# A change to a kernel

A Trainium2 kernel in Tile. Each change is traced through the code before it is run; then its result is given, and at the end why.

## The inputs

From the reference program:

~~~python
D_MODEL = 1024
BATCH = 1
SEQ = 512
DEPTH = 1
ATTN_HEADS = 8
ATTN_KV_HEADS = 2
ATTN_GROUP = ATTN_HEADS // ATTN_KV_HEADS
ATTN_HEAD_DIM = 64
ATTN_WIDTH = ATTN_HEADS * ATTN_HEAD_DIM
KV_WIDTH = ATTN_KV_HEADS * ATTN_HEAD_DIM
WINDOW = 128
ATTN_BLOCK = 128
HGRN_HEADS = 4
HGRN_DK = 128
HGRN_DV = 128
HGRN_WIDTH = HGRN_HEADS * HGRN_DK
HGRN_V_WIDTH = HGRN_HEADS * HGRN_DV
HGRN_CHUNK = 32
N_BRANCHES = 2
IN_WIDTH = ATTN_WIDTH + 2 * KV_WIDTH + 2 * HGRN_WIDTH + 2 * HGRN_V_WIDTH + N_BRANCHES * D_MODEL
PEER_HEADS = 8
PEER_N_KEYS = 128
PEER_N_EXPERTS = PEER_N_KEYS * PEER_N_KEYS
PEER_KEY_DIM = 128
PEER_TOPK = 16
PEER_TOKEN_BLOCK = 128
EPS = 1e-6
MASK_VALUE = -1e30
kernel_name = "hybrid_swa_hgrn2_peer_gated_block"
_drawn_inputs = setup_inputs
def setup_inputs(seed: int = 0) -> dict:
    key = jax.random.key(seed)
    ks = jax.random.split(key, 16)
    f32 = jnp.float32
    n = jax.random.normal
    return {
        "x": n(ks[0], (BATCH, SEQ, D_MODEL), f32),
        "norm_mix_g": 1.0 + 0.02 * n(ks[1], (DEPTH, D_MODEL), f32),
        "w_in": n(ks[2], (DEPTH, D_MODEL, IN_WIDTH), f32) * D_MODEL ** -0.5,
        "attn_sinks": n(ks[3], (DEPTH, ATTN_HEADS), f32),
        "hgrn_lb_logits": 0.1 * n(ks[4], (DEPTH + 1, HGRN_WIDTH), f32),
        "hgrn_norm_g": 1.0 + 0.02 * n(ks[5], (DEPTH, HGRN_DV), f32),
        "w_attn_proj": n(ks[6], (DEPTH, ATTN_WIDTH, D_MODEL), f32) * ATTN_WIDTH ** -0.5,
        "w_hgrn_proj": n(ks[7], (DEPTH, HGRN_V_WIDTH, D_MODEL), f32) * HGRN_V_WIDTH ** -0.5,
        "w_out": n(ks[8], (DEPTH, D_MODEL, D_MODEL), f32) * D_MODEL ** -0.5,
        "norm_ffn_g": 1.0 + 0.02 * n(ks[9], (DEPTH, D_MODEL), f32),
        "w_peer_q": n(ks[10], (DEPTH, D_MODEL, PEER_HEADS * 2 * PEER_KEY_DIM), f32) * D_MODEL ** -0.5,
        "peer_keys": n(ks[11], (DEPTH, 2, PEER_HEADS, PEER_N_KEYS, PEER_KEY_DIM), f32) * PEER_KEY_DIM ** -0.5,
        "peer_u": n(ks[12], (DEPTH, PEER_N_EXPERTS, D_MODEL), f32) * D_MODEL ** -0.5,
        "peer_v": n(ks[13], (DEPTH, PEER_N_EXPERTS, D_MODEL), f32) * PEER_HEADS ** -0.5,
        "norm_final_g": 1.0 + 0.02 * n(ks[14], (D_MODEL,), f32),
    }
def setup_inputs(seed=0):
    import zlib
    import numpy as np
    out = dict(_drawn_inputs(seed))
    spreads = {}
    factors = {'hgrn_lb_logits': 4.489, 'hgrn_norm_g': 3.296, 'norm_final_g': 8.269, 'norm_ffn_g': 3.128}
    for name, (base, spread) in spreads.items():
        noise = np.random.default_rng([zlib.crc32(name.encode()), seed]).standard_normal(out[name].shape)
        drawn = base * np.exp(spread * noise) if base else spread * noise
        out[name] = __import__('jax').numpy.asarray(drawn.astype(out[name].dtype))
    for name, factor in factors.items():
        out[name] = (out[name] * factor).astype(out[name].dtype)
    return out
~~~

## The kernel

This version passes the check below. Parts that the changes do not touch are left out, as marked.

~~~python
import numpy as np
import concourse.bass as bass
from concourse import mybir
from concourse.act_sets import SETS
F32 = mybir.dt.float32
F32R = mybir.dt.float32r
F16 = mybir.dt.float16
I32 = mybir.dt.int32
U32 = mybir.dt.uint32
AF = mybir.ActivationFunctionType
OP = mybir.AluOpType
AX = mybir.AxisListType
PSUM = bass.MemoryType.PSUM
DRAM = bass.MemoryType.DRAM
P = 128
D = 1024
KD = D // P
S = 512
NB = S // P
AH, AKV, AG, HD = 8, 2, 4, 64
HH = 4
CH = 32
PH, TK = 8, 16
NE = 128
X = 32
XR = P // X
XG = P // XR
T0 = P + X
DT = S - T0
DB = NB - 1
EPS = 1e-6
EXP_LN_SET = [s.name for s in SETS].index("natural_log_exp_and_others")
RND = 1.5 * 2.0 ** 23
EQB = 1
GS = 4096.0
GC = 4
TG = 16
QT = 4
OT = 8
LOOK = 26
LATE = 17
S4 = 3
HB = 2
VPRE = 2
GLAG = 3
GB = 4
TAILC = 2
HELD = 5
LASTU = 2
EARLY = 16
UEND = 116
TL = 2
F1 = 1.5
def host(inp):
    g = {k: np.asarray(v) for k, v in inp.items()}
    A = np.ascontiguousarray
    w = g["w_in"][0]
    o = np.cumsum([0, 512, 128, 128, 512, 512, 512, 512, 1024, 1024])
    aq, ak, av, hq, hf, hi, hg, ga, gh = [w[:, o[i]:o[i + 1]] for i in range(9)]
    aq = aq.reshape(D, AKV, AG, HD).transpose(0, 2, 1, 3).reshape(D, 512)
    def fm(m):
        return m.reshape(KD, P, m.shape[1] // P, P).transpose(2, 1, 0, 3)
    def tm(m):
        return m.reshape(KD // 2, 2, P, m.shape[1]).transpose(0, 2, 1, 3)
    wa = g["w_attn_proj"][0].reshape(AKV, AG, HD, D).transpose(1, 0, 2, 3).reshape(AG, P, KD, P)
    wh = g["w_hgrn_proj"][0].reshape(HH, P, KD, P)
    wo = g["w_out"][0]
    u = g["peer_u"][0]
    v = g["peer_v"][0]
    i = np.arange(P)
    same = (i[:, None] // CH) == (i[None, :] // CH)
    tri = (same & (i[:, None] <= i[None, :])).astype(np.float32)
    later = (same & (i[:, None] > i[None, :])).astype(np.float32)
    dist = (i[:, None] + P) - np.arange(2 * P)[None, :]
    ok = (dist >= 0) & (dist < P)
    dist = np.where(ok, dist, 1e36).astype(np.float32)
    const = np.concatenate(
        [np.eye(P, dtype=np.float32), tri, later, dist,
         np.full((P, P), 1.0 / P, np.float32),
         np.broadcast_to(np.repeat(np.arange(TK, dtype=np.float32), NB), (P, TK * NB)),
         np.broadcast_to(np.repeat(np.arange(P, dtype=np.float32), QT), (P, P * QT)),
         (i[:, None] % X == i[None, :X]).astype(np.float32)], 1)
    return {
        "x": A(g["x"][0]),
        "xt": A(g["x"][0].T.reshape(KD, P, S)),
        "gmix": A(g["norm_mix_g"][0].reshape(KD, P).T),
        "gffn": A(g["norm_ffn_g"]),
        "gfin": A(g["norm_final_g"].reshape(1, D)),
        "lb": A(g["hgrn_lb_logits"].reshape(1, 2, 512)),
        "sinks": A(g["attn_sinks"]),
        "ghg": A(g["hgrn_norm_g"].reshape(P, 1)),
        "wfm": A(np.concatenate([fm(hq), fm(aq), fm(ak), fm(av), fm(hg),
                                 np.stack([fm(ga), fm(gh)], 1).reshape(16, P, KD, P)])),
        "wtm": A(np.stack([tm(hf), tm(hi)])),
        "wmg": A(np.concatenate([wa, wh]).transpose(2, 1, 0, 3)),
        "wout": A(np.stack([tm(wo[:, :512]), tm(wo[:, 512:])])),
        "wq": A(fm(g["w_peer_q"][0])),
        "keys": A(g["peer_keys"][0].transpose(1, 0, 3, 2).reshape(2 * PH, P, NE)),
# ... lines 99 to 104 left out
def layer(nc, tc, a, out, probe=None, upto=99):
    probe = probe or (lambda *x: None)
    V, ACT, PE, POOL, SP = nc.vector, nc.scalar, nc.tensor, nc.gpsimd, nc.sync
    from contextlib import ExitStack
    es = ExitStack()
    oc = es.enter_context(tc.tile_pool(name="oc", bufs=1))
    cur = {}
    dr = es.enter_context(tc.tile_pool(name="dr", bufs=1, space=DRAM))
    uid = [0]
    def nm(s):
        uid[0] += 1
        return f"{s}_{uid[0]}"
    def bank(shape=(P, 512), tag="m"):
        pool, bufs = cur["ps"]
        return pool.tile(list(shape), F32, tag=tag, bufs=bufs[tag], name=nm("b"))
    def s4(shape, dt=F32):
        return oc.tile(list(shape), dt, tag="s4", bufs=S4, name=nm("s4"))
    def e8(shape, dt=F32):
        return oc.tile(list(shape), dt, tag="e8", bufs=3, name=nm("e8"))
    def hi_of(dst, src):
        ACT.activation(dst, src, AF.Copy)
    def lo_of(dst, src, hi):
        V.tensor_tensor(dst, src, hi.bitcast(F32), op=OP.subtract)
    def wload(src, shape, parts=1, eng=None):
        raw = s4(shape)
        n = shape[1] // parts
        for i in range(parts):
            m = slice(i * n, (i + 1) * n)
            cur["dma"] = SP.dma_start(raw[:, m], src[:, m])
        return wsplit(raw, shape, parts, eng)
    def wsplit(raw, shape, parts=1, eng=None):
        hi = oc.tile(list(shape), F32R, tag="hi", bufs=HB, name=nm("hi"))
        lo = oc.tile(list(shape), F32R, tag="lo", bufs=HB, name=nm("lo"))
        n = shape[1] // parts
        for i in range(parts):
            m = slice(i * n, (i + 1) * n)
            hi_of(hi[:, m], raw[:, m])
            (eng or V).tensor_tensor(lo[:, m], raw[:, m], hi[:, m].bitcast(F32), op=OP.subtract)
        return hi, lo
    ident = oc.tile([P, P], F32, name="ident")
    ghg = oc.tile([P, 1], F32, name="ghg")
    h20 = oc.tile([P, D], F32, name="h20")
    epst = oc.tile([P, 1], F32, name="epst")
    V.memset(epst, EPS)
    def rstd_of(src, scr, n=D):
        ss = oc.tile([P, 1], F32, tag="ss", bufs=8, name=nm("ss"))
        ACT.activation(scr, src, AF.Square, accum_out=ss)
        r = oc.tile([P, 1], F32, tag="ss", bufs=8, name=nm("rs"))
        ACT.activation(r, ss, AF.Ln, bias=epst, scale=1.0 / n)
        ACT.activation(r, r, AF.Exp, scale=-0.5)
        return r
    def exp_ln_set():
        i = mybir.InstLoadActFuncSet(name=nc.get_next_instruction_name(), ins=[], outs=[], act_func_set_id=EXP_LN_SET)
        return tc.keep_in_program_order(ACT.add_instruction(i)).ins
    def big(shape, dt):
        return oc.tile(list(shape), dt, tag="hT", bufs=2, name=nm("hT"))
    NPT = DT // TG
    zX = dr.tile([X, D], F32, name="zX")
    Gd = dr.tile([NE // GC, P, NPT, GC * TG], F32, name="Gd")
    with tc.tile_pool(name="front", bufs=1) as fr, tc.tile_pool(name="psf", bufs=1, space=PSUM) as psf:
        cur["ps"] = psf, {"p": 4, "m": 4}
        def s2(shape=(P, 512), dt=F32):
            return fr.tile(list(shape), dt, tag="s2", bufs=22, name=nm("s2"))
        def t2(shape=(P, 512), dt=F32):
            return fr.tile(list(shape), dt, tag="t2", bufs=11, name=nm("t2"))
        def gt(shape=(P, 512), dt=F32):
            return fr.tile(list(shape), dt, tag="g", bufs=20, name=nm("g"))
        gm = fr.tile([P, KD], F32, name="gm")
        ones = fr.tile([P, P], F32, name="ones")
        tri = fr.tile([P, P], F32, name="tri")
        later = fr.tile([P, P], F32, name="later")
        dist = fr.tile([P, 2 * P], F32, name="dist")
        sink = fr.tile([P, AH], F32, name="sink")
        hh_, hl_ = big([P, KD, S], F32R), big([P, KD, S], F32R)
        sumsq = fr.tile([P, S], F32, name="sumsq")
# ... lines 180 to 192 left out
        rs = fr.tile([P, S], F32, name="rs")
        rc = fr.tile([P, NB], F32, name="rc")
        def rms():
            rb = bank()
            PE.matmul(rb, ones, sumsq, start=True, stop=True)
            cb = bank((P, NB))
            for n in range(NB):
                PE.matmul(cb[:, n:n + 1], sumsq[:, n * P:(n + 1) * P], ones[:, 0:1], start=True, stop=True)
            for r, b in ((rc, cb), (rs, rb)):
                ACT.activation(r, b, AF.Ln, bias=epst, scale=P / D)
                ACT.activation(r, r, AF.Exp, scale=-0.5)
        def proj_tm(j):
            bs = [bank(tag="p") for _ in range(NB)]
            for kk in range(KD // 2):
                if j == 0:
                    tokens(2 * kk)
                wh, wl = wload(a["wtm"][j, kk], [P, 2, 512], 2 if j == 0 and kk == 0 else 1)
                if j == 0:
                    tokens(2 * kk + 1)
                if j == 0 and kk == 3:
                    with tc.issue_after(ld):
                        rms()
                for k2 in range(2):
                    k = 2 * kk + k2
                    for n in range(NB):
                        t = slice(n * P, (n + 1) * P)
                        PE.matmul(bs[n], hh_[:, k, t], wh[:, k2, :], start=k == 0, stop=False)
                        PE.matmul(bs[n], hl_[:, k, t], wh[:, k2, :], start=False, stop=False)
                        PE.matmul(bs[n], hh_[:, k, t], wl[:, k2, :], start=False, stop=k == KD - 1)
            return bs
        def mm3(b, wh, wl, rh, rl, ks, start, stop):
            for i, k in enumerate(ks):
                PE.matmul(b, wh[:, k, :], rh(i), start=start and i == 0, stop=False)
                PE.matmul(b, wh[:, k, :], rl(i), start=False, stop=False)
            for i, k in enumerate(ks):
                PE.matmul(b, wl[:, k, :], rh(i), start=False, stop=stop and i == len(ks) - 1)
        def proj_fm(ct):
            wh, wl = wload(a["wfm"][ct], [P, KD, P])
            b = bank(tag="p")
            mm3(b, wh, wl, lambda i: hh_[:, i, :], lambda i: hl_[:, i, :], range(KD), True, True)
            return b
        ktm, logf = [], []
        POOL.dma_start(gm, a["gmix"])
        POOL.dma_start(ones, a["const"][:, 5 * P:6 * P])
        ld = exp_ln_set()
        fb = proj_tm(0)
        lg = t2()
        lg1 = t2()
        ACT.dma_start(lg, a["lb"][:, 0, :].to_broadcast([P, 512]))
        ACT.dma_start(lg1, a["lb"][:, 1, :].to_broadcast([P, 512]))
        ACT.dma_start(ident, a["const"][:, 0:P])
        ACT.dma_start(tri, a["const"][:, P:2 * P])
        ACT.dma_start(later, a["const"][:, 2 * P:3 * P])
        ACT.dma_start(dist, a["const"][:, 3 * P:5 * P])
        ACT.dma_start(sink, a["sinks"].to_broadcast([P, AH]))
        ACT.dma_start(ghg, a["ghg"])
        trim = fr.tile([P, P], I32, name="trim")
        V.tensor_copy(trim, tri)
        mx = t2()
        V.tensor_tensor(mx, lg, lg1, op=OP.max)
        V.tensor_tensor(lg, lg, mx, op=OP.subtract)
        V.tensor_tensor(lg1, lg1, mx, op=OP.subtract)
# ... lines 255 to 257 left out
        V.tensor_tensor(lg1, lg, lg1, op=OP.add)
        V.reciprocal(mx, lg1)
        lb = gt()
        V.tensor_tensor(lb, lg, mx, op=OP.mult)
# ... lines 262 to 299 left out
        for i in range(2):
            z = fr.tile([P, HH, P], F32, name=f"am{i}")
# ... lines 302 to 306 left out
        for n in range(NB):
# ... lines 308 to 354 left out
            so = fr.tile([P, HH], F32, tag="sm", bufs=12, name=nm("so"))
# ... lines 356 to 373 left out
        V.tensor_tensor(kf, proj_fm(8), rs, op=OP.mult)
        vf = t2()
        V.tensor_tensor(vf, proj_fm(9), rs, op=OP.mult)
# ... lines 377 to 383 left out
        for n in range(NB):
            K = P if n == 0 else 2 * P
            k0 = 0 if n == 0 else (n - 1) * P
            hpb = 512 // K
            mx = fr.tile([P, AH], F32, tag="sm", bufs=12, name=nm("mx"))
# ... lines 389 to 402 left out
            sk = fr.tile([P, AH], F32, tag="sm", bufs=12, name=nm("sk"))
# ... lines 404 to 407 left out
            sm = fr.tile([P, AH], F32, tag="sm", bufs=12, name=nm("sm"))
# ... lines 409 to 448 left out
        oh, ol = [], []
# ... lines 450 to 496 left out
        xs_ = dr.tile([NB, P, D], F32, name="x2s")
        ld = exp_ln_set()
        gb = []
        for hf in range(2):
            gb.append(gt())
            SP.dma_start(gb[hf], a["gffn"][:, hf * 512:(hf + 1) * 512].to_broadcast([P, 512]))
        def norm2(n):
            s2_ = oc.tile([P, 2], F32, tag="s2_", bufs=4, name=nm("s2_"))
# ... lines 505 to 509 left out
            r = oc.tile([P, 1], F32, tag="ss", bufs=8, name=nm("rs"))
# ... lines 511 to 519 left out
        def turn(n, h2):
            t = slice(n * P, (n + 1) * P)
            for hf in range(2):
                b = bank((P, 4, P))
                for k in range(4):
                    PE.transpose(b[:, k, :], h2[hf][:, k * P:(k + 1) * P], ident)
                hi_of(zh[:, 4 * hf:4 * hf + 4, t], b)
                lo_of(zl[:, 4 * hf:4 * hf + 4, t], b, zh[:, 4 * hf:4 * hf + 4, t])
# ... lines 528 to 562 left out
    with tc.tile_pool(name="peer", bufs=1) as pp, tc.tile_pool(name="psp", bufs=1, space=PSUM) as psp, ExitStack() as ps:
# ... lines 564 to 566 left out
        KEEP = LOOK + LATE + E8S
        extra = [e8([P, 5, DT]) for _ in range(2)]
        extra = [t[:, i] for t in extra for i in range(5)]
        def gel_tile(c):
            i = c % KEEP
            if i < LOOK:
                return pp.tile([P, DT], F32, tag="gel", bufs=LOOK, name=nm("gel"))
            if i < LOOK + LATE:
                return cur["gel2"].tile([P, DT], F32, tag="gel2", bufs=LATE, name=nm("gel"))
            return extra[i - LOOK - LATE]
# ... lines 577 to 592 left out
        def act_chunk(c):
            for _ in act_pieces(c):
                pass
        todo = iter(range(NE))
        nu = [0]
        def fill(n):
            for _ in range(n):
                c = next(todo, None)
                if c is not None:
                    act_chunk(c)
                    nu[0] += 1
        work = []
        def piece(limit):
            while len(work) < 2 and nu[0] < limit:
                work.append(act_pieces(next(todo), True))
                next(work[-1])
                nu[0] += 1
            if work and next(work[0], 0) == 0:
                work.pop(0)
        gta = pp.tile([P, NB, PH * TK], F32, name="gta")
        i12 = pp.tile([P, 2, NB, PH * TK], F32, name="i12")
        iok = pp.tile([P, P, QT], F16, name="iok")
        axt = e8([P, 2, D])
        class Sparse:
            def __init__(self, n, w):
                self.n, self.w = n, w
                self.idx = pp.tile([P, w], I32, name=f"idx{n}")
                self.gate = gta[:, 0, :] if n == 0 else pp.tile([P, w], F32, name=f"gate{n}")
                self.act = pp.tile([P, w], F32, name=f"act{n}")
                self.wt = pp.tile([P, w], F32, name=f"wt{n}")
                self.ax = axt[:, n, :]
        sp0, sp1 = Sparse(0, PH * TK), Sparse(1, XG)
        idxt = pp.tile([P, PH * TK], I32, name="idxt")
        steps = [(sp0, "un", j) for j in range(sp0.w)] + [(sp1, "un", j) for j in range(sp1.w)] \
            + [(sp1, "v", j) for j in range(sp1.w)] + [(sp0, "v", j) for j in range(sp0.w)]
        NS = len(steps)
        gq = []
        def gather(i):
            b, src, j = steps[i]
            t = cur["ga"].tile([P, D], F32, tag="ga", bufs=GB, name=nm("ga"))
            tc.keep_in_program_order(POOL.indirect_dma_start(
                out=t, out_offset=None, in_=a[src], in_offset=bass.IndirectOffsetOnAxis(ap=b.idx[:, j:j + 1], axis=0)))
            gq.append(t)
        def sparse(i):
            t = gq.pop(0)
            b, src, j = steps[i]
            if src == "un":
                V.scalar_tensor_tensor(t, t, 1.0, h20, op0=OP.mult, op1=OP.mult, accum_out=b.act[:, j:j + 1])
                if j == b.w - 1:
                    ACT.activation(b.act, b.act, AF.Gelu)
                    V.tensor_tensor(b.wt, b.act, b.gate, op=OP.mult)
                    if b is sp0:
                        for r in range(XR):
                            POOL.dma_start(h20[r * X:(r + 1) * X, :], zX)
            elif j == 0:
                V.tensor_scalar(b.ax, t, b.wt[:, j:j + 1], None, op0=OP.mult)
            else:
                V.scalar_tensor_tensor(b.ax, t, b.wt[:, j:j + 1], b.ax, op0=OP.mult, op1=OP.add)
        nga, nsp = [0], [0]
        def pace(goal, after):
            while nga[0] < min(goal, NS):
                gather(nga[0])
                nga[0] += 1
                if nga[0] > GLAG:
                    with tc.issue_after(after):
                        sparse(nsp[0])
                    nsp[0] += 1
        with tc.tile_pool(name="win", bufs=1) as wp:
            iota = wp.tile([P, TK, NB], F16, name="iota")
            io32 = wp.tile([P, TK, NB], F32, name="io32")
            SP.dma_start(io32, a["const"][:, 6 * P:6 * P + TK * NB].rearrange("p (a n) -> p a n", n=NB))
            V.tensor_copy(iota, io32)
            iok32 = wp.tile([P, P, QT], F32, name="iok32")
            SP.dma_start(iok32, a["const"][:, 6 * P + TK * NB:6 * P + TK * NB + P * QT].rearrange("p (i t) -> p i t", t=QT))
            V.tensor_copy(iok, iok32)
            def w16(shape, dt, tag, bufs=2):
                return wp.tile(list(shape), dt, tag=tag, bufs=bufs, name=nm(tag))
            NK = (P, NB, TK)
            def route(h, tv, ti):
                hs = slice(h * TK, (h + 1) * TK)
                v1, v2 = tv[:, 0], tv[:, 1]
                cand = w16((P, NB, 64), F32, "cand")
                V.tensor_tensor(cand[:, :, 0:16], v1[:, :, 0:1].to_broadcast([P, NB, 16]), v2, op=OP.add)
                V.tensor_tensor(cand[:, :, 16:40].rearrange("p h (a b) -> p h a b", a=3),
                                v1[:, :, 1:4].unsqueeze(3).to_broadcast([P, NB, 3, 8]),
                                v2[:, :, 0:8].unsqueeze(2).to_broadcast([P, NB, 3, 8]), op=OP.add)
                V.tensor_tensor(cand[:, :, 40:56].rearrange("p h (a b) -> p h a b", a=4),
                                v1[:, :, 4:8].unsqueeze(3).to_broadcast([P, NB, 4, 4]),
                                v2[:, :, 0:4].unsqueeze(2).to_broadcast([P, NB, 4, 4]), op=OP.add)
                V.tensor_tensor(cand[:, :, 56:64], v1[:, :, 8:16],
                                v2[:, :, 0:1].to_broadcast([P, NB, 8]), op=OP.add)
                best = w16(NK, F32, "best")
                pos = w16(NK, U32, "pos")
                for n in range(NB):
                    c2 = w16((P, 64), F32, "c2")
                    V.max(best[:, n, 0:8], cand[:, n, :])
                    V.max_index(pos[:, n, 0:8], best[:, n, 0:8], cand[:, n, :])
                    V.match_replace(out=c2, in_to_replace=best[:, n, 0:8], in_values=cand[:, n, :],
                                    imm_value=-3.0e38)
                    V.max(best[:, n, 8:16], c2)
                    V.max_index(pos[:, n, 8:16], best[:, n, 8:16], c2)
                gate = gta[:, :, hs]
                ge = w16(NK, F32, "ge")
                nb_ = w16((P, NB), F32, "nb")
                V.tensor_scalar(nb_, best[:, :, 0], -1.0, None, op0=OP.mult)
                sm = w16((P, NB), F32, "gsm")
                for n in range(NB):
                    ACT.activation(ge[:, n], best[:, n], AF.Exp, bias=nb_[:, n:n + 1], accum_out=sm[:, n:n + 1])
                V.reciprocal(sm, sm)
                for n in range(NB):
                    ACT.activation(gate[:, n], ge[:, n], AF.Copy, scale=sm[:, n:n + 1])
                k16 = w16((P, 2, TK, NB), F16, "k16")
                for w in range(2):
                    ACT.activation(k16[:, w].rearrange("p a n -> p n a"), ti[:, w], AF.Copy)
                pf = w16(NK, F32, "pf")
                ACT.activation(pf, pos, AF.Copy)
                x8 = w16(NK, F32, "x8")
                ACT.activation(x8, pos, AF.Copy, scale=0.125, bias=-0.4375)
                x4 = w16(NK, F32, "x4")
                ACT.activation(x4, pos, AF.Copy, scale=0.25, bias=-0.375)
                yield
                af = w16(NK, F32, "af")
                tf = w16(NK, F32, "tf")
                V.tensor_scalar(tf, pf, RND - 48.0, RND, op0=OP.add, op1=OP.max)
                V.scalar_tensor_tensor(tf, x8, RND - 1.0, tf, op0=OP.add, op1=OP.max)
                V.scalar_tensor_tensor(tf, x4, RND - 6.0, tf, op0=OP.add, op1=OP.max)
                ACT.activation(af, tf, AF.Copy, bias=-RND)
                st = w16(NK, F32, "st")
                V.tensor_scalar(st, af, 8.0, 8.0, op0=OP.mult, op1=OP.add)
                V.scalar_tensor_tensor(st, af, 16.0, st, op0=OP.mult, op1=OP.min)
                V.tensor_scalar(tf, af, 4.0, 24.0, op0=OP.mult, op1=OP.add)
                V.tensor_tensor(st, st, tf, op=OP.min)
                V.scalar_tensor_tensor(st, af, 48.0, st, op0=OP.add, op1=OP.min)
                r16 = w16((P, 2, TK, NB), F16, "r16")
                ACT.activation(r16[:, 0].rearrange("p k n -> p n k"), af, AF.Copy)
                V.tensor_tensor(r16[:, 1].rearrange("p k n -> p n k"), pf, st, op=OP.subtract)
                shape = [P, 2 * TK, TK, NB]
                eq = w16(shape, F16, "eq", EQB)
                V.tensor_tensor(eq, iota.unsqueeze(1).to_broadcast(shape),
                                r16.rearrange("p w k n -> p (w k) n").unsqueeze(2).to_broadcast(shape),
                                op=OP.is_equal)
                e4 = eq.rearrange("p (w k) a n -> p w k (a n)", w=2)
                V.tensor_tensor(e4, e4, k16.rearrange("p w a n -> p w (a n)").unsqueeze(2)
                                .to_broadcast([P, 2, TK, TK * NB]), op=OP.mult)
                for m_ in (8, 4, 2):
                    V.tensor_tensor(eq[:, :, 0:m_, :], eq[:, :, 0:m_, :], eq[:, :, m_:2 * m_, :], op=OP.add)
                V.tensor_tensor(i12[:, :, :, hs].rearrange("p w n k -> p w k n"),
                                eq[:, :, 0, :].rearrange("p (w k) n -> p w k n", w=2),
                                eq[:, :, 1, :].rearrange("p (w k) n -> p w k n", w=2), op=OP.add)
            tv = ti = None
            routing = iter(())
            for hp in range(2 * PH):
                h, p_ = divmod(hp, 2)
                if p_ == 0:
                    tv = w16((P, 2, NB, TK), F32, "tv", 3)
                    ti = w16((P, 2, NB, TK), U32, "ti", 3)
                ky = wp.tile([P, NE], F32, tag="ky", bufs=3, name=nm("ky"))
                SP.dma_start(ky, a["keys"][hp])
                if hp == 0:
                    q = q0
                else:
                    wh, wl = wload(a["wq"][hp], [P, KD, P])
                    b = bank()
                    mm3(b, wh, wl, lambda k: zh[:, k, :], lambda k: zl[:, k, :], range(KD), True, True)
                    q = wp.tile([P, S], F32, tag="qp", bufs=2, name=nm("qp"))
                    ACT.activation(q, b, AF.Copy)
                sb = bank((P, NB, NE))
                for n in range(NB):
                    PE.matmul(sb[:, n, :], q[:, n * P:(n + 1) * P], ky, start=True, stop=True)
                fill(int(F1 * (hp + 1)) - int(F1 * hp))
                next(routing, None)
                for n in range(NB):
                    sc = sb[:, n, :]
                    v_, i_ = tv[:, p_, n, :], ti[:, p_, n, :]
                    m = wp.tile([P, NE], F32, tag="mr", bufs=4, name=nm("mr"))
                    V.max(v_[:, 0:8], sc)
                    V.max_index(i_[:, 0:8], v_[:, 0:8], sc)
                    V.match_replace(out=m, in_to_replace=v_[:, 0:8], in_values=sc, imm_value=-3.0e38)
                    V.max(v_[:, 8:16], m)
                    V.max_index(i_[:, 8:16], v_[:, 8:16], m)
                if p_ == 1:
                    routing = route(h, tv, ti)
            for _ in routing:
                pass
            for n, dst in ((0, sp0.idx), (1, idxt)):
                e = w16((P, PH * TK), F32, "e")
                V.scalar_tensor_tensor(e, i12[:, 0, n, :], float(NE), i12[:, 1, n, :], op0=OP.mult, op1=OP.add)
                ACT.activation(dst, e, AF.Copy)
            for r in range(XR):
                p_, c_ = slice(r * X, (r + 1) * X), slice(r * XG, (r + 1) * XG)
                SP.dma_start(sp1.idx[p_, :], idxt[0:X, c_])
                SP.dma_start(sp1.gate[p_, :], gta[0:X, 1, c_])
        cur["ga"] = ps.enter_context(tc.tile_pool(name="gap", bufs=1, reuse_waits="tile"))
        cur["gel2"] = ps.enter_context(tc.tile_pool(name="gel2", bufs=1, reuse_waits="tile"))
        with tc.tile_pool(name="gb", bufs=1, reuse_waits="tile") as gp:
            iT = gp.tile([P, 2, DT], F16, name="iT")
            gs = gp.tile([P, DT], F32, name="gs")
            g16 = gp.tile([P, 2, DT], F16, name="g16")
            fill(2)
            for n in range(1, NB):
                f = X if n == 1 else 0
                t = slice((n - 1) * P - X + f, n * P - X)
                b = bank((P, 4, P))
                for w in range(2):
                    PE.transpose(b[:, w, :], i12[:, w, n, :], ident)
                PE.transpose(b[:, 2, :], gta[:, n, :], ident)
                ACT.activation(iT[:, :, t], b[:, 0:2, f:], AF.Copy)
                ACT.activation(gs[:, t], b[:, 2, f:], AF.Copy, scale=GS)
                V.tensor_copy(g16[:, 0, t], gs[:, t])
                V.tensor_tensor(g16[:, 1, t], gs[:, t], g16[:, 0, t], op=OP.subtract)
            NQ = OT // QT
            shape = [P, NQ, P, QT]
            for s_ in range(NPT):
                G_ = gp.tile([P, NE, TG], F32, tag="G", bufs=2, name=nm("G"))
                for o in range(TG // OT):
                    t = slice(s_ * TG + o * OT, s_ * TG + (o + 1) * OT)
                    def row(x):
                        return x.rearrange("p (q t) -> p q t", t=QT).unsqueeze(2).to_broadcast(shape)
                    ioq = iok.unsqueeze(1).to_broadcast(shape)
                    oh = gp.tile([P, 3, NQ, P, QT], F16, tag="oh", bufs=2, name=nm("oh"))
                    V.tensor_tensor(oh[:, 0], ioq, row(iT[:, 0, t]), op=OP.is_equal)
                    V.tensor_tensor(oh[:, 2], ioq, row(iT[:, 1, t]), op=OP.is_equal)
                    V.tensor_tensor(oh[:, 1], oh[:, 2], row(g16[:, 0, t]), op=OP.mult)
                    last = V.tensor_tensor(oh[:, 2], oh[:, 2], row(g16[:, 1, t]), op=OP.mult)
                    for q in range(NQ):
                        b = bank((P, QT, P))
                        for i in range(QT):
                            for w in range(2):
                                lastg = tc.keep_in_program_order(PE.matmul(b[:, i, :], oh[:, 0, q, :, i], oh[:, 1 + w, q, :, i], start=w == 0, stop=w == 1))
                        m = o * OT + q * QT
                        ACT.activation(G_[:, :, m:m + QT].rearrange("p c t -> p t c"), b, AF.Copy)
                        piece(KEEP - HELD)
                ACT.dma_start(Gd.rearrange("g p s f -> s p g f")[s_], G_.rearrange("p (g c) t -> p g (c t)", c=GC))
                pace((s_ + 1) // 3, last.ins)
        late = ps.enter_context(tc.tile_pool(name="late", bufs=1, reuse_waits="tile"))
        cur["late"] = late
        acc = [[bank() for _ in range(2)] for _ in range(DB)]
        fold = late.tile([P, X], F32, name="fold")
        SP.dma_start(fold, a["const"][:, 6 * P + TK * NB + P * QT:])
        vraw = {}
        def v_load(c):
            if c < NE:
                vraw[c] = late.tile([P, D], F32, tag="vr", bufs=2, name=nm("vr"))
                SP.dma_start(vraw[c], a["vc"][c])
        gts = {}
        def g_load(g):
            if g < NE // GC:
                gts[g] = late.tile([P, NPT, GC * TG], F32, tag="gt", bufs=2, name=nm("gt"))
                return SP.dma_start(gts[g], Gd[g])
        with tc.issue_after(lastg.ins):
            fill(KEEP - nu[0] - LASTU)
        for c in range(VPRE):
            v_load(c)
        g0 = g_load(0)
        pace(EARLY, last.ins)
        with tc.issue_after(lastg.ins), tc.issue_after(g0.ins):
            fill(LASTU)
        def scale_of(ss, n):
            r = oc.tile([P, 1], F32, tag="ss", bufs=8, name=nm("rs"))
            with tc.issue_after(ld):
                ACT.activation(r[0:n, :], ss, AF.Ln, bias=epst[0:n, :], scale=1.0 / D)
                ACT.activation(r[0:n, :], r[0:n, :], AF.Exp, scale=-0.5)
            return r[0:n, :]
        def final_rows(y, add, t, n):
            s2_ = oc.tile([P, 2], F32, tag="s2_", bufs=4, name=nm("s2_"))
            sq = s4([P, D])
            for hf in range(2):
                d = slice(hf * 512, (hf + 1) * 512)
                V.tensor_tensor(y[:, d], y[:, d], add[hf], op=OP.add)
                ACT.activation(sq[0:n, d], y[:, d], AF.Square, accum_out=s2_[0:n, hf:hf + 1])
            ss = oc.tile([P, 1], F32, tag="ss", bufs=8, name=nm("rs"))
            V.tensor_tensor(ss[0:n, :], s2_[0:n, 0:1], s2_[0:n, 1:2], op=OP.add)
            r = scale_of(ss[0:n, :], n)
            for hf in range(2):
                d = slice(hf * 512, (hf + 1) * 512)
                V.scalar_tensor_tensor(y[:, d], y[:, d], r, gf[0:n, d], op0=OP.mult, op1=OP.mult)
                (SP, ACT)[hf].dma_start(out[t:t + n, d], y[:, d])
        todo_u = NE - nu[0]
        nu0 = nu[0]
        ready = []
        for c in range(NE):
            if c % GC == 0:
                g_load(c // GC + 1)
            gtile = gts[c // GC][:, :, (c % GC) * TG:(c % GC + 1) * TG]
            v_load(c + VPRE)
            vh, vl = wsplit(vraw.pop(c), [P, D])
            w = late.tile([P, DT], F32, tag="w", bufs=2, name=nm("w"))
            V.scalar_tensor_tensor(w.rearrange("p (s t) -> p s t", t=TG), gel.pop(c).rearrange("p (s t) -> p s t", t=TG),
                                   1.0 / GS, gtile, op0=OP.mult, op1=OP.mult)
            whi = late.tile([P, DT], F32R, tag="whi", bufs=2, name=nm("whi"))
            hi_of(whi, w)
            wlo = late.tile([P, DT], F32R, tag="wlo", bufs=2, name=nm("wlo"))
            last = V.tensor_tensor(wlo, w, whi.bitcast(F32), op=OP.subtract)
            ready.append((c, whi, wlo, vh, vl))
            if c < NE - TL or c == NE - 1:
                for tb in range(DB):
                    t = slice(tb * P, min(tb * P + P, DT))
                    m = t.stop - t.start
                    for i, whi, wlo, vh, vl in ready:
                        for hf in range(2):
                            d = slice(hf * 512, (hf + 1) * 512)
                            PE.matmul(acc[tb][hf][0:m, :], whi[:, t], vh[:, d], start=i == 0, stop=False)
                            PE.matmul(acc[tb][hf][0:m, :], whi[:, t], vl[:, d], start=False, stop=False)
                            PE.matmul(acc[tb][hf][0:m, :], wlo[:, t], vh[:, d], start=False, stop=i == NE - 1)
                ready = []
            fill(min(NE, nu0 + -(-todo_u * (c + 1) // UEND)) - nu[0])
            share = (c + 1 + nu[0] - nu0) / (NE - TAILC + todo_u)
            if c == NE - 8:
                ld = exp_ln_set()
                yt = [e8([P, 2, D]) for _ in range(2)]
                ys = [yt[n // 2][:, n % 2, :] for n in range(NB)]
                gf = h20
                SP.dma_start(gf, a["gfin"].to_broadcast([P, D]))
                xf = xs_.rearrange("n p d -> (n p) d")
                yx = s4([P, D])
                SP.dma_start(yx[0:X, :], xf[P:T0])
                for n in range(NB):
                    t = T0 + (n - 1) * P if n else 0
                    m = min(P, S - t)
                    SP.dma_start(ys[n][0:m, :], xf[t:t + m])
            if c == NE - 6:
                assert nsp[0] >= NS - sp0.w
                bs = []
                for hf in range(2):
                    bs.append(bank(tag="p"))
                    PE.matmul(bs[hf][0:X, :], fold[:, 0:X], sp1.ax[:, hf * 512:(hf + 1) * 512], start=True, stop=True)
                final_rows(yx[0:X, :], [b[0:X, :] for b in bs], P, X)
            pace(EARLY + (NS - EARLY) * share, last.ins)
        while nsp[0] < NS:
            sparse(nsp[0])
            nsp[0] += 1
        final_rows(ys[0], [sp0.ax[:, 0:512], sp0.ax[:, 512:]], 0, P)
        for n in range(DB):
            m = min(P, DT - n * P)
            final_rows(ys[n + 1][0:m, :], [acc[n][hf][0:m, :] for hf in range(2)], T0 + n * P, m)
    es.close()
def kernel(**inputs):
# ... lines 930 to 934 left out
    args = {k: nc.dram_tensor(k, v.shape, mybir.dt.from_np(v.dtype), kind="ExternalInput").ap()
            for k, v in arrays.items()}
    out = nc.dram_tensor("out", (S, D), F32, kind="ExternalOutput").ap()
# ... lines 938 to 942 left out
~~~

## The check

Each version is built for the chip and then run in the instruction-level simulator with its race detector on. The run must end, and the outputs must be finite and agree with the reference within bounds. A version can fail by a data race, a semaphore race, a deadlock, NaN or inf, wrong values, a read of memory that it has not written, or a refusal by the build. The simulator fills memory that was never written with NaN and refuses most reads of bytes that still belong to an earlier tile. Tile gives a tile its slot at its first write; tiles of one tag take their slots in the order in which the code first writes them, while other ready work may be reordered; a deadlock over slots is found when the kernel is built.

## Change 1, to the kernel above

~~~diff
--- before.py
+++ after.py
@@ -35,8 +35,8 @@
 GS = 4096.0
 GC = 4
 TG = 16
-QT = 4
-OT = 8
+QT = 8
+BT = 4
 LOOK = 26
 LATE = 17
 S4 = 3
@@ -44,7 +44,7 @@
 VPRE = 2
 GLAG = 3
 GB = 4
-TAILC = 2
+TAILC = 5
 HELD = 5
 LASTU = 2
 EARLY = 16
@@ -77,7 +77,7 @@
     const = np.concatenate(
         [np.eye(P, dtype=np.float32), tri, later, dist,
          np.full((P, P), 1.0 / P, np.float32),
-         np.broadcast_to(np.repeat(np.arange(TK, dtype=np.float32), NB), (P, TK * NB)),
+         np.broadcast_to(np.repeat(np.arange(TK, dtype=np.float32), 2 * NB), (P, TK * 2 * NB)),
          np.broadcast_to(np.repeat(np.arange(P, dtype=np.float32), QT), (P, P * QT)),
          (i[:, None] % X == i[None, :X]).astype(np.float32)], 1)
     return {
@@ -232,7 +232,7 @@
             mm3(b, wh, wl, lambda i: hh_[:, i, :], lambda i: hl_[:, i, :], range(KD), True, True)
             return b
         ktm, logf = [], []
-        POOL.dma_start(gm, a["gmix"])
+        ACT.dma_start(gm, a["gmix"])
         POOL.dma_start(ones, a["const"][:, 5 * P:6 * P])
         ld = exp_ln_set()
         fb = proj_tm(0)
@@ -658,32 +658,35 @@
                         sparse(nsp[0])
                     nsp[0] += 1
         with tc.tile_pool(name="win", bufs=1) as wp:
-            iota = wp.tile([P, TK, NB], F16, name="iota")
-            io32 = wp.tile([P, TK, NB], F32, name="io32")
-            SP.dma_start(io32, a["const"][:, 6 * P:6 * P + TK * NB].rearrange("p (a n) -> p a n", n=NB))
-            V.tensor_copy(iota, io32)
+            io32 = wp.tile([P, TK, 2 * NB], F32, name="io32")
+            SP.dma_start(io32, a["const"][:, 6 * P:6 * P + TK * 2 * NB].rearrange("p (a n) -> p a n", n=2 * NB))
+            iotas = {}
+            for n in (NB, 2 * NB):
+                iotas[n] = wp.tile([P, TK, n], F16, name=f"iota{n}")
+                V.tensor_copy(iotas[n], io32[:, :, 0:n])
             iok32 = wp.tile([P, P, QT], F32, name="iok32")
-            SP.dma_start(iok32, a["const"][:, 6 * P + TK * NB:6 * P + TK * NB + P * QT].rearrange("p (i t) -> p i t", t=QT))
+            SP.dma_start(iok32, a["const"][:, 6 * P + TK * 2 * NB:6 * P + TK * 2 * NB + P * QT].rearrange("p (i t) -> p i t", t=QT))
             V.tensor_copy(iok, iok32)
             def w16(shape, dt, tag, bufs=2):
                 return wp.tile(list(shape), dt, tag=tag, bufs=bufs, name=nm(tag))
-            NK = (P, NB, TK)
-            def route(h, tv, ti):
-                hs = slice(h * TK, (h + 1) * TK)
+            def route(h0, tv, ti):
+                NB2 = tv.shape[2]
+                NK = (P, NB2, TK)
+                iota = iotas[NB2]
                 v1, v2 = tv[:, 0], tv[:, 1]
-                cand = w16((P, NB, 64), F32, "cand")
-                V.tensor_tensor(cand[:, :, 0:16], v1[:, :, 0:1].to_broadcast([P, NB, 16]), v2, op=OP.add)
+                cand = w16((P, NB2, 64), F32, "cand")
+                V.tensor_tensor(cand[:, :, 0:16], v1[:, :, 0:1].to_broadcast([P, NB2, 16]), v2, op=OP.add)
                 V.tensor_tensor(cand[:, :, 16:40].rearrange("p h (a b) -> p h a b", a=3),
-                                v1[:, :, 1:4].unsqueeze(3).to_broadcast([P, NB, 3, 8]),
-                                v2[:, :, 0:8].unsqueeze(2).to_broadcast([P, NB, 3, 8]), op=OP.add)
+                                v1[:, :, 1:4].unsqueeze(3).to_broadcast([P, NB2, 3, 8]),
+                                v2[:, :, 0:8].unsqueeze(2).to_broadcast([P, NB2, 3, 8]), op=OP.add)
                 V.tensor_tensor(cand[:, :, 40:56].rearrange("p h (a b) -> p h a b", a=4),
-                                v1[:, :, 4:8].unsqueeze(3).to_broadcast([P, NB, 4, 4]),
-                                v2[:, :, 0:4].unsqueeze(2).to_broadcast([P, NB, 4, 4]), op=OP.add)
+                                v1[:, :, 4:8].unsqueeze(3).to_broadcast([P, NB2, 4, 4]),
+                                v2[:, :, 0:4].unsqueeze(2).to_broadcast([P, NB2, 4, 4]), op=OP.add)
                 V.tensor_tensor(cand[:, :, 56:64], v1[:, :, 8:16],
-                                v2[:, :, 0:1].to_broadcast([P, NB, 8]), op=OP.add)
+                                v2[:, :, 0:1].to_broadcast([P, NB2, 8]), op=OP.add)
                 best = w16(NK, F32, "best")
                 pos = w16(NK, U32, "pos")
-                for n in range(NB):
+                for n in range(NB2):
                     c2 = w16((P, 64), F32, "c2")
                     V.max(best[:, n, 0:8], cand[:, n, :])
                     V.max_index(pos[:, n, 0:8], best[:, n, 0:8], cand[:, n, :])
@@ -691,17 +694,19 @@
                                     imm_value=-3.0e38)
                     V.max(best[:, n, 8:16], c2)
                     V.max_index(pos[:, n, 8:16], best[:, n, 8:16], c2)
-                gate = gta[:, :, hs]
+                    if n == NB - 1 and NB2 > NB:
+                        yield
                 ge = w16(NK, F32, "ge")
-                nb_ = w16((P, NB), F32, "nb")
+                nb_ = w16((P, NB2), F32, "nb")
                 V.tensor_scalar(nb_, best[:, :, 0], -1.0, None, op0=OP.mult)
-                sm = w16((P, NB), F32, "gsm")
-                for n in range(NB):
+                sm = w16((P, NB2), F32, "gsm")
+                for n in range(NB2):
                     ACT.activation(ge[:, n], best[:, n], AF.Exp, bias=nb_[:, n:n + 1], accum_out=sm[:, n:n + 1])
                 V.reciprocal(sm, sm)
-                for n in range(NB):
-                    ACT.activation(gate[:, n], ge[:, n], AF.Copy, scale=sm[:, n:n + 1])
-                k16 = w16((P, 2, TK, NB), F16, "k16")
+                for n in range(NB2):
+                    h = h0 + n // NB
+                    ACT.activation(gta[:, n % NB, h * TK:(h + 1) * TK], ge[:, n], AF.Copy, scale=sm[:, n:n + 1])
+                k16 = w16((P, 2, TK, NB2), F16, "k16")
                 for w in range(2):
                     ACT.activation(k16[:, w].rearrange("p a n -> p n a"), ti[:, w], AF.Copy)
                 pf = w16(NK, F32, "pf")
@@ -723,29 +728,33 @@
                 V.tensor_scalar(tf, af, 4.0, 24.0, op0=OP.mult, op1=OP.add)
                 V.tensor_tensor(st, st, tf, op=OP.min)
                 V.scalar_tensor_tensor(st, af, 48.0, st, op0=OP.add, op1=OP.min)
-                r16 = w16((P, 2, TK, NB), F16, "r16")
+                r16 = w16((P, 2, TK, NB2), F16, "r16")
                 ACT.activation(r16[:, 0].rearrange("p k n -> p n k"), af, AF.Copy)
                 V.tensor_tensor(r16[:, 1].rearrange("p k n -> p n k"), pf, st, op=OP.subtract)
-                shape = [P, 2 * TK, TK, NB]
+                shape = [P, 2 * TK, TK, NB2]
                 eq = w16(shape, F16, "eq", EQB)
                 V.tensor_tensor(eq, iota.unsqueeze(1).to_broadcast(shape),
                                 r16.rearrange("p w k n -> p (w k) n").unsqueeze(2).to_broadcast(shape),
                                 op=OP.is_equal)
                 e4 = eq.rearrange("p (w k) a n -> p w k (a n)", w=2)
                 V.tensor_tensor(e4, e4, k16.rearrange("p w a n -> p w (a n)").unsqueeze(2)
-                                .to_broadcast([P, 2, TK, TK * NB]), op=OP.mult)
+                                .to_broadcast([P, 2, TK, TK * NB2]), op=OP.mult)
                 for m_ in (8, 4, 2):
                     V.tensor_tensor(eq[:, :, 0:m_, :], eq[:, :, 0:m_, :], eq[:, :, m_:2 * m_, :], op=OP.add)
-                V.tensor_tensor(i12[:, :, :, hs].rearrange("p w n k -> p w k n"),
-                                eq[:, :, 0, :].rearrange("p (w k) n -> p w k n", w=2),
-                                eq[:, :, 1, :].rearrange("p (w k) n -> p w k n", w=2), op=OP.add)
+                for i in range(NB2 // NB):
+                    hs = slice((h0 + i) * TK, (h0 + i + 1) * TK)
+                    ns = slice(i * NB, (i + 1) * NB)
+                    V.tensor_tensor(i12[:, :, :, hs].rearrange("p w n k -> p w k n"),
+                                    eq[:, :, 0, ns].rearrange("p (w k) n -> p w k n", w=2),
+                                    eq[:, :, 1, ns].rearrange("p (w k) n -> p w k n", w=2), op=OP.add)
             tv = ti = None
             routing = iter(())
             for hp in range(2 * PH):
                 h, p_ = divmod(hp, 2)
-                if p_ == 0:
-                    tv = w16((P, 2, NB, TK), F32, "tv", 3)
-                    ti = w16((P, 2, NB, TK), U32, "ti", 3)
+                two = h < PH - 2
+                if p_ == 0 and not (two and h % 2):
+                    tv = w16((P, 2, NB * (1 + two), TK), F32, "tv", 3)
+                    ti = w16((P, 2, NB * (1 + two), TK), U32, "ti", 3)
                 ky = wp.tile([P, NE], F32, tag="ky", bufs=3, name=nm("ky"))
                 SP.dma_start(ky, a["keys"][hp])
                 if hp == 0:
@@ -763,15 +772,16 @@
                 next(routing, None)
                 for n in range(NB):
                     sc = sb[:, n, :]
-                    v_, i_ = tv[:, p_, n, :], ti[:, p_, n, :]
+                    n_ = n + NB * (two and h % 2)
+                    v_, i_ = tv[:, p_, n_, :], ti[:, p_, n_, :]
                     m = wp.tile([P, NE], F32, tag="mr", bufs=4, name=nm("mr"))
                     V.max(v_[:, 0:8], sc)
                     V.max_index(i_[:, 0:8], v_[:, 0:8], sc)
                     V.match_replace(out=m, in_to_replace=v_[:, 0:8], in_values=sc, imm_value=-3.0e38)
                     V.max(v_[:, 8:16], m)
                     V.max_index(i_[:, 8:16], v_[:, 8:16], m)
-                if p_ == 1:
-                    routing = route(h, tv, ti)
+                if p_ == 1 and not (two and h % 2 == 0):
+                    routing = route(h - two, tv, ti)
             for _ in routing:
                 pass
             for n, dst in ((0, sp0.idx), (1, idxt)):
@@ -794,33 +804,31 @@
                 t = slice((n - 1) * P - X + f, n * P - X)
                 b = bank((P, 4, P))
                 for w in range(2):
-                    PE.transpose(b[:, w, :], i12[:, w, n, :], ident)
+                    PE.transpose(b[:, w, :], i12[:, 1 - w, n, :], ident)
                 PE.transpose(b[:, 2, :], gta[:, n, :], ident)
                 ACT.activation(iT[:, :, t], b[:, 0:2, f:], AF.Copy)
                 ACT.activation(gs[:, t], b[:, 2, f:], AF.Copy, scale=GS)
-                V.tensor_copy(g16[:, 0, t], gs[:, t])
-                V.tensor_tensor(g16[:, 1, t], gs[:, t], g16[:, 0, t], op=OP.subtract)
-            NQ = OT // QT
-            shape = [P, NQ, P, QT]
+                V.tensor_copy(g16[:, 1, t], gs[:, t])
+                V.tensor_tensor(g16[:, 0, t], gs[:, t], g16[:, 1, t], op=OP.subtract)
+            shape = [P, 2, P, QT]
+            ioq = iok.unsqueeze(1).to_broadcast(shape)
             for s_ in range(NPT):
                 G_ = gp.tile([P, NE, TG], F32, tag="G", bufs=2, name=nm("G"))
-                for o in range(TG // OT):
-                    t = slice(s_ * TG + o * OT, s_ * TG + (o + 1) * OT)
-                    def row(x):
-                        return x.rearrange("p (q t) -> p q t", t=QT).unsqueeze(2).to_broadcast(shape)
-                    ioq = iok.unsqueeze(1).to_broadcast(shape)
-                    oh = gp.tile([P, 3, NQ, P, QT], F16, tag="oh", bufs=2, name=nm("oh"))
-                    V.tensor_tensor(oh[:, 0], ioq, row(iT[:, 0, t]), op=OP.is_equal)
-                    V.tensor_tensor(oh[:, 2], ioq, row(iT[:, 1, t]), op=OP.is_equal)
-                    V.tensor_tensor(oh[:, 1], oh[:, 2], row(g16[:, 0, t]), op=OP.mult)
-                    last = V.tensor_tensor(oh[:, 2], oh[:, 2], row(g16[:, 1, t]), op=OP.mult)
-                    for q in range(NQ):
-                        b = bank((P, QT, P))
-                        for i in range(QT):
+                for o in range(TG // QT):
+                    t = slice(s_ * TG + o * QT, s_ * TG + (o + 1) * QT)
+                    oh = gp.tile([P, 3, P, QT], F16, tag="oh", bufs=2, name=nm("oh"))
+                    V.tensor_tensor(oh[:, 1:3], ioq, iT[:, :, t].unsqueeze(2).to_broadcast(shape), op=OP.is_equal)
+                    last = V.tensor_tensor(oh[:, 0:2], oh[:, 1:2].to_broadcast(shape),
+                                           g16[:, :, t].unsqueeze(2).to_broadcast(shape), op=OP.mult)
+                    for q in range(QT // BT):
+                        b = bank((P, BT, P))
+                        for i in range(BT):
                             for w in range(2):
-                                lastg = tc.keep_in_program_order(PE.matmul(b[:, i, :], oh[:, 0, q, :, i], oh[:, 1 + w, q, :, i], start=w == 0, stop=w == 1))
-                        m = o * OT + q * QT
-                        ACT.activation(G_[:, :, m:m + QT].rearrange("p c t -> p t c"), b, AF.Copy)
+                                lastg = tc.keep_in_program_order(PE.matmul(
+                                    b[:, i, :], oh[:, 2, :, q * BT + i], oh[:, 1 - w, :, q * BT + i],
+                                    start=w == 0, stop=w == 1))
+                        m = o * QT + q * BT
+                        ACT.activation(G_[:, :, m:m + BT].rearrange("p c t -> p t c"), b, AF.Copy)
                         piece(KEEP - HELD)
                 ACT.dma_start(Gd.rearrange("g p s f -> s p g f")[s_], G_.rearrange("p (g c) t -> p g (c t)", c=GC))
                 pace((s_ + 1) // 3, last.ins)
@@ -828,7 +836,7 @@
         cur["late"] = late
         acc = [[bank() for _ in range(2)] for _ in range(DB)]
         fold = late.tile([P, X], F32, name="fold")
-        SP.dma_start(fold, a["const"][:, 6 * P + TK * NB + P * QT:])
+        SP.dma_start(fold, a["const"][:, 6 * P + TK * 2 * NB + P * QT:])
         vraw = {}
         def v_load(c):
             if c < NE:
@@ -888,9 +896,9 @@
                 for tb in range(DB):
                     t = slice(tb * P, min(tb * P + P, DT))
                     m = t.stop - t.start
-                    for i, whi, wlo, vh, vl in ready:
-                        for hf in range(2):
-                            d = slice(hf * 512, (hf + 1) * 512)
+                    for hf in range(2):
+                        d = slice(hf * 512, (hf + 1) * 512)
+                        for i, whi, wlo, vh, vl in ready:
                             PE.matmul(acc[tb][hf][0:m, :], whi[:, t], vh[:, d], start=i == 0, stop=False)
                             PE.matmul(acc[tb][hf][0:m, :], whi[:, t], vl[:, d], start=False, stop=False)
                             PE.matmul(acc[tb][hf][0:m, :], wlo[:, t], vh[:, d], start=False, stop=i == NE - 1)
@@ -918,10 +926,11 @@
                     PE.matmul(bs[hf][0:X, :], fold[:, 0:X], sp1.ax[:, hf * 512:(hf + 1) * 512], start=True, stop=True)
                 final_rows(yx[0:X, :], [b[0:X, :] for b in bs], P, X)
             pace(EARLY + (NS - EARLY) * share, last.ins)
-        while nsp[0] < NS:
-            sparse(nsp[0])
-            nsp[0] += 1
-        final_rows(ys[0], [sp0.ax[:, 0:512], sp0.ax[:, 512:]], 0, P)
+            if c == NE - 3:
+                while nsp[0] < NS:
+                    sparse(nsp[0])
+                    nsp[0] += 1
+                final_rows(ys[0], [sp0.ax[:, 0:512], sp0.ax[:, 512:]], 0, P)
         for n in range(DB):
             m = min(P, DT - n * P)
             final_rows(ys[n + 1][0:m, :], [acc[n][hf][0:m, :] for hf in range(2)], T0 + n * P, m)
~~~

### Trace

1. The hunks in order.
- Constants: `QT` 4 to 8, `OT` replaced by `BT = 4`, `TAILC` 2 to 5.
- `const`: the small iota has 16*8 = 128 columns instead of 64, and the key iota has 128*8 = 1024 instead of 512.
- `gm` loads from the ACT queue instead of POOL.
- `win`: `io32` and `iok32` change shape, and `iota` becomes `iotas[4]` and `iotas[8]`.
- `route` takes `h0` and a block count `NB2` of 4 or 8, and gains a second `yield`.
- Score loop: `tv` and `ti` serve two heads while `h < PH - 2`.
- One-hot build: the `iT` and `g16` planes are swapped, and `oh` becomes `[P, 3, P, QT]`.
- `fold` gets a new offset, and the `acc` matmuls put `hf` outside `ready`.
- The end of `sparse` and `final_rows(ys[0])` move to `c == NE - 3`.

2. Do the const offsets agree? eye, tri and later take 3P, dist 2P and ones P, so the small iota starts at 6P = 768 and ends at 896. The key iota runs 896 to 1920, and `fold` reads from `6 * P + TK * 2 * NB + P * QT` = 1920 for 32 columns. `iotas[4]` copies `io32[:, :, 0:4]`, whose value is `a` in each column. The three readers match the host layout.

3. `gm` on ACT: it is the same tile with the same source, and Tile places the wait for its reader. The reader in `tokens` is left out, but no name changes.

4. Is `oh` used correctly with the planes swapped? `i12[:, 1 - w, n, :]` puts the second index in `iT[:, 0]` and the first in `iT[:, 1]`. `oh[:, 1:3]` therefore holds second-index hits in plane 1 and first-index hits in plane 2. The multiply writes `oh[:, 0:2]` from `oh[:, 1:2]` broadcast. Plane 0 is written first from plane 1 times `g16[:, 0]`, the low part; then plane 1 overwrites itself element for element with the high part. The Trainium skill's page on VectorE states that `tensor_tensor` has no 2-port mode, so the second half does not run ahead of the first. The matmul takes `oh[:, 2]` as lhsT and `oh[:, 1 - w]` as rhs: high at w=0, low at w=1. The rows are the first index as before, and a bank holds 4*128 fp32 = 2 KiB.

5. Space. `oh` is 3*128*8*2 = 6144 B a slot, as 3*2*128*4*2 was. `iok` grows from 1024 to 2048 B. Printed sum while `gb` is open:
- `oc`: 512 + 4096 + 12288 (s4) + 24576 (e8) + 16384 (hi, lo) + 32768 (hT) + about 448 = 91072.
- `pp`: 36608 + 2048 + 4096 + 2048 + 1536 + 512 + 512 = 47360.
- `gb`: 16384 + 12288 + 3*1408 = 32896.
- `gap` 16384 and `gel2` 23936.

The total is 211648 against about 212992 B. It fits by about 1,200 B on printed lines. The home of `q0` is left out, so that margin stays open. During `win` the sum is about 183000 B, which is easy.

6. Does `share` reach the end in time? `UEND` = 116 makes `nu[0] - nu0` equal `todo_u` from c=114. At c=122 the share is (123 + todo_u)/(123 + todo_u) = 1, so the goal is 320 = `NS`. All gathers are issued, with `nsp` at 317. At c=125 the loop runs the last three and `final_rows(ys[0])` follows. `ys` and `gf` were set at c=120. At c=126 and c=127 `min(goal, NS)` leaves `pace` idle. The assert at c=122 needs 192, and c=121 already gives over 300.

7. `acc` reorder: `ready` has one entry for c<126 and two at c=127. Each accumulator still sees i=0 with `start` first and i=127 with `stop` last. Nothing changes in the sums.

8. `tv` indices. For h=0: `two` is True, so a tile of 8 blocks is made and `n_` = 0..3. For h=1: no new tile, `n_` = 4..7. For h=6 and h=7: 4 blocks, and `NB * (two and h % 2)` is 4*False = 0. All blocks are written before their `route` reads them. `gta[:, n % NB, h * TK:...]` with `h = h0 + n // NB` sends block 5 of the pair (0,1) to head 1, token block 1, as it should.

9. Does every `route` generator run to its end? A pair's generator has three segments: up to the new `yield` at n=3, up to the old `yield` after `x4`, and the rest with the write of `i12[:, :, :, hs]`. The loop advances it by one `next(routing, None)` per hp.
- First pair: created at the end of hp=3. hp=4 gives segment 1, hp=5 segment 2, hp=6 segment 3, and hp=7 is empty. The replacement at the end of hp=7 costs nothing.
- Middle pair (2,3): created at hp=7, advanced at 8, 9 and 10. Complete.
- Last pair (4,5): h=5, p_=1 is hp=11. hp=12 gives segment 1 and hp=13 segment 2.

10. What happens at the end of hp=13? There h=6, `two = h < PH - 2` is False, and p_=1, so `if p_ == 1 and not (two and h % 2 == 0)` is true. `routing = route(h - two, tv, ti)` replaces the generator of heads 4 and 5, which is still suspended at its second `yield`. Nothing drains it first: `for _ in routing: pass` stands after the loop and sees only `route(7)`. `route(6)`, with two segments, gets hp=14 and hp=15 and completes; `route(7)` is drained.

11. What is missing? Segment 3 for heads 4 and 5 is never traced. It holds the only write of `i12[:, :, :, 64:96]`, with `hs` = 64:80 and 80:96. The `gta` columns were written in segment 2, so the gates are present. No printed line clears `i12`: it is made by `pp.tile([P, 2, NB, PH * TK], F32, name="i12")` and written only inside `route`.

12. Who reads it? After the loop, `V.scalar_tensor_tensor(e, i12[:, 0, n, :], float(NE), i12[:, 1, n, :], ...)` reads all 128 columns for n=0 and n=1, columns 64 to 95 included. Those bytes hold NaN, or data of a closed `front` tile. The transposes of `i12[:, 1 - w, n, :]` read them as well. Without a check on the read, `sp0.idx` would get junk row indices for the gathers.

13. Ranking. The lost third segment is certain on every schedule, because it is decided while the Python traces. Step 5 leaves a small chance of a build refusal, which would come earlier. The forecast is that the version fails first on the read of unwritten `i12` columns at the `e` computation. NaN is the other face of the same fault.

Verdict before the run: it reads memory that it has not written, or goes out of bounds (chance of passing: 4 in 100).

### Result

The version read memory that it had not written, or went out of bounds.

~~~text
RuntimeError: Attempt to read data for sbuf tensor i12_3075 (id: 404) accessed memory that's potentially conflicting with
  - dist_77 (line 176, 
~~~

## Trying a fix

Steps 10 to 12 found this: the message, cut after "line 176,", names `i12_3075` as the tensor read and `dist_77`, a `front` tile, as the conflicting owner. The repair finishes heads 4 and 5 before `routing` is rebound; no other printed rebinding drops a segment.

~~~diff
--- before.py
+++ after.py
@@ -782,4 +782,6 @@
                     V.max_index(i_[:, 8:16], v_[:, 8:16], m)
                 if p_ == 1 and not (two and h % 2 == 0):
+                    for _ in routing:
+                        pass
                     routing = route(h - two, tv, ti)
             for _ in routing:
~~~

At hp=13 the drain runs the third segment of heads 4 and 5, so columns 64 to 95 of `i12` get their write. At hp=3, 7 and 15 the generator being replaced is empty or finished. The single `eq` slot is still written in head order, and no tile is added. What remains is the margin of about 1,200 B of step 5 and any fault in the `oh` build or the tail that the early stop hid. A pass is likelier. Chance of passing: 83 in 100.

The patched version passed the check.

The run confirms that tracing the third segment at `hp` = 13 suffices; it was not run on a chip. This cures the fault and gives up only spreading that segment into a later `hp` trip. Removing the new `yield` would also mend it, at the cost of the finer split. "no tile is added" is false: the segment writes more tiles, `af`, `tf`, `st`, `r16` and `eq`, in existing tags. The other hunks were not tested alone.

## Why change 1 failed

The rule is that `i12` bytes must be written before they are read; it comes from the stated check, and the missing write from the code.

In the original kernel each `route` had one yield, so two segments: two `hp` trips finished every one but the last, and the drain after the loop finished that.

A chip would be harmed (not run): stale bytes become expert indices in `sp0.idx` and wrong one-hots.

The trace in hindsight. Steps 10 and 11 decided it, and they hold. Recounted: const offsets 768, 896, 1920; the printed space sum 211648 B, about 1,200 B under about 208 KiB; a share of 1 at c = 122; 320 gathers with 317 consumed. Of the two alternatives in step 12, the message shows data of a closed `front` tile. Step 3 rested on the left-out `tokens` and step 5 on the unseen home of `q0`; the pass of the patched version settles that the build does not refuse for space. That `e` is the first reader stays likely only, since the message names no reading instruction.

To carry over. When a generator that emits instructions gains a yield or its spacing changes, count its segments against the `next` calls before each replacement, above all where paired work changes to single work, and check that the last segment's writes are traced.
